# A change to a kernel

A Trainium2 kernel in raw Bass. Each change is traced through the code before it is run; then its result is given, and at the end why.

## The inputs

From the reference program:

~~~python
D_MODEL = 1024
BATCH = 1
SEQ = 1024
DEPTH = 2
CHUNK = 64
N_MEM = 256
EPS = 1e-6
A_HEADS = 8
A_HEAD_DIM = 64
A_WIDTH = A_HEADS * A_HEAD_DIM
IDX_HEADS = 4
IDX_DIM = 64
TOPK_MAX = 256
Q_BLOCK = 128
S5_WIDTH = D_MODEL - A_WIDTH
S5_GROUP = 16
S5_GROUPS = S5_WIDTH // S5_GROUP
S5_STATE = 64
CONV_WIDTH = 3
X_HEADS = 4
X_HEAD_DIM = 128
X_WIDTH = X_HEADS * X_HEAD_DIM
D_FF = 2816
N_EVEN = (DEPTH + 1) // 2
N_ODD = DEPTH // 2
EVEN_SPLIT_SIZES = (A_WIDTH, A_HEAD_DIM, A_HEAD_DIM, IDX_HEADS * IDX_DIM, IDX_DIM, IDX_HEADS, S5_WIDTH)
EVEN_IN = A_WIDTH + 2 * A_HEAD_DIM + IDX_HEADS * IDX_DIM + IDX_DIM + IDX_HEADS + S5_WIDTH
kernel_name = "hybrid_dsa_s5_shortconv_trunk"
~~~

The reference program's inputs, by name, type and shape:

~~~text
x: float32 [1, 1024, 1024]
mem: float32 [1, 256, 1024]
norm_mix: float32 [2, 1024]
norm_x: float32 [2, 1024]
norm_mem: float32 [2, 1024]
norm_ffn: float32 [2, 1024]
even_w_in: float32 [1, 1024, 1476]
even_w_out: float32 [1, 1024, 1024]
a_q_norm: float32 [1, 64]
a_k_norm: float32 [1, 64]
s5_lam_re: float32 [1, 32, 64]
s5_lam_im: float32 [1, 32, 64]
s5_log_step: float32 [1, 32]
s5_b_re: float32 [1, 32, 64, 16]
s5_b_im: float32 [1, 32, 64, 16]
s5_c_re: float32 [1, 32, 16, 64]
s5_c_im: float32 [1, 32, 16, 64]
s5_d: float32 [1, 512]
s5_w_glu: float32 [1, 512, 512]
s5_b_glu: float32 [1, 512]
odd_w_in: float32 [1, 1024, 3072]
odd_conv_w: float32 [1, 3, 1024]
odd_conv_b: float32 [1, 1024]
odd_w_out: float32 [1, 1024, 1024]
x_w_q: float32 [2, 1024, 512]
x_w_kv: float32 [2, 1024, 1024]
x_w_o: float32 [2, 512, 1024]
x_q_norm: float32 [2, 128]
x_k_norm: float32 [2, 128]
f_w_up: float32 [2, 1024, 5632]
f_conv_w: float32 [2, 3, 2816]
f_conv_b: float32 [2, 2816]
f_w_down: float32 [2, 2816, 1024]
~~~

## The kernel

This version passes the check below. Parts that the changes do not touch are left out, as marked.

~~~python
from contextlib import ExitStack
import concourse.bass as bass
from concourse import mybir
F32 = mybir.dt.float32
R32 = mybir.dt.float32r
ACT = mybir.ActivationFunctionType
ALU = mybir.AluOpType
AXX = mybir.AxisListType.X
P = 128
D = 1024
T = 1024
KT = D // P
HALF = 512
# ... lines 14 to 16 left out
AH, AD = 8, 64
IH = 4
S5L = 8
NCH = T // S5L
NG, GC, NS = 32, 16, 64
NPR = NG // 2
# ... lines 23 to 25 left out
FT = FF // P
GRP = 2
NGRP = FT // GRP
OGRP = KT // GRP
EPS = 1e-6
NEG = -1.0e30
VW = AD + IH
TWO_PI = 6.283185307179586
PI_A = 6.28125
PI_B = 0.0019350051879882812
PI_C = TWO_PI - PI_A - PI_B
RAW, WSL = 2, 4
# ... lines 38 to 43 left out
PANEL0, TILE0 = {}, {}
# ... lines 45 to 50 left out
PCOLS = {}
# ... lines 52 to 58 left out
    PCOLS[_n] = _c
    _c += _w
NSMALL = PCOLS["lre"]
NPAR = _c
GROUPED_NORM = {"mlp0": "ffn0", "odd": "mix1", "mlp1": "ffn1"}
NORMS = ["mix0", "x0", "ffn0", "mix1", "x1", "ffn1", "end"]
def norm_base(name, tag):
    before = NORMS[:NORMS.index(tag)]
    if name in ("nb", "diag", "R"):
        return sum(t not in ("x0", "x1") for t in before)
    if name == "x":
        return KT * sum(t != "mix0" for t in before)
# ... lines 71 to 77 stand in the diff
def build(nc, A):
    ctx = ExitStack()
    with ctx:
        sems = {}
        def S(name):
            if name not in sems:
                sems[name] = ctx.enter_context(nc.semaphore(name))
            return sems[name]
# ... lines 86 to 90 left out
        def at(name, shape, dt, offset):
            return nc.alloc_sbuf_tensor_at(name, shape, dt, offset=offset)
        K = 1024
        oX, oGX, oRAW, oWS, oHID = region(32 * K), region(64 * K), region(RAW * 4 * K), region(WSL * 8 * K), region(32 * K)
        oKV, oR, oSQ = region(8 * K), region(4 * K), region(4 * K)
        oT0 = region(4 * (T + 8))
        oT = [oT0] + [region(4 * K) for _ in range(4)]
# ... lines 98 to 101 left out
        X = at("X", [P, KT, T], F32, oX)
        GH = at("GH", [P, KT, T], R32, oGX)
        GL = at("GL", [P, KT, T], R32, oGX + 32 * K)
        RAWS = at("RAWS", [P, RAW, 8, P], F32, oRAW)
# ... lines 106 to 109 left out
        R = at("R", [P, T], F32, oR)
# ... lines 111 to 114 left out
        ident = at("ident", [P, P], F32, oCON)
# ... lines 116 to 125 left out
        cnt = at("cnt", [P, 8], F32, oSM + 64 + 576)
# ... lines 127 to 130 left out
        KK = at("KK", [P, T], F32, oHID + 16 * K)
        IQ = at("IQ", [P, 2, T], F32, oHID + 20 * K)
        IK = at("IK", [P, T], F32, oHID + 28 * K)
# ... lines 134 to 139 stand in the diff
            SC[b] = at(f"SC{b}", [P, (b + 1) * P], F32, o)
            o += 4 * (b + 1) * P
        RL = at("RL", [P, 2, T], F32, o)
        BI = [at(f"BI{i}", [P, T], F32, o + i * 4 * K) for i in range(2)]
# ... lines 144 to 148 left out
        MS = [at(f"MS{i}", [P, T], F32, oT[1 + i]) for i in range(2)]
        PP = [at(f"PP{i}", [P, T], F32, oT[3 + i]) for i in range(2)]
# ... lines 151 to 157 stand in the diff
        WTR = at("WTR", [P, NPR, P], F32, oGX + 32 * K)
        WTI = at("WTI", [P, NPR, P], F32, oGX + 40 * K)
        HR = at("HR", [P, NPR, NCH], F32, oGX + 32 * K)
        HI = at("HI", [P, NPR, NCH], F32, oGX + 40 * K)
        YT = at("YT", [P, 4, S5L, NCH], F32, oGX + 32 * K)
        KS = at("KS", [GC, NG, P], F32, oGX + 48 * K)
        GR = at("GR", [P, NPR, NCH], F32, oGX + 48 * K)
        GI = at("GI", [P, NPR, NCH], F32, oGX + 56 * K)
        YS = at("YS", [P, NG, NCH], F32, oGX + 48 * K)
# ... lines 167 to 174 stand in the diff
        YB = at("YB", [P, 4, T], F32, oT[1])
        ZT = [at(f"ZT{i}", [P, T], F32, oKV + i * 4 * K) for i in range(2)]
        BBR = at("BBR", [P, NPR, GC], F32, oT[0])
        BBI = at("BBI", [P, NPR, GC], F32, oT[0] + 1024)
        BT = at("BT", [P, NPR, GC], F32, oT[0] + 2048)
# ... lines 180 to 192 left out
        PS = nc.alloc_psum_tensor("PS", [P, 8, HALF], F32)
# ... lines 194 to 196 left out
        def bank2(b):
            return PS[:, b:b + 2, :].rearrange("p a b -> p (a b)")
        def par(name, i=0, w=1):
            c = PCOLS[name]
            return PAR[:, c + i:c + i + w]
        UD = nc.dram_tensor("u_bounce", [NG, GC, S5L, NCH], F32, kind="Internal").ap()
        YD = nc.dram_tensor("y_bounce", [NG, GC, S5L, NCH], F32, kind="Internal").ap()
        mm = nc.tensor.matmul
        block = ctx.enter_context(nc.Block())
        @block.sync
# ... lines 207 to 216 stand in the diff
                    sp.wait_ge(S("raw_free"), i * RAW + (s - (RAW - 1)))
                    sp.dma_start(RAWS[:, s, :, :],
                                 rounds[bass.ds(i, 1), s].rearrange("o p k m -> p (o k) m")
                                 ).then_inc(S(f"raw_full{s}"), 16)
        @block.gpsimd
        def _(pool):
            g = nc.gpsimd
            g.memset(ident[:], 0.0).then_inc(S("con"), 1)
            g.memset(ones[:], 1.0).then_inc(S("ones"), 1)
            g.memset(bones[:], 0.0).then_inc(S("con"), 1)
            g.memset(epsc[:, 0:1], EPS).then_inc(S("con"), 1)
            g.memset(epsc[:, 1:2], TWO_PI / 4).then_inc(S("con"), 1)
            g.memset(T0[:], 0.0).then_inc(S("con"), 1)
            pool.wait_ge(S("con"), 5)
            g.affine_select(out=ident[:], in_=ident[:], compare_op=ALU.not_equal, fill=1.0, base=0,
                            pattern=[[-1, P]], channel_multiplier=1).then_inc(S("con"), 1)
# ... lines 233 to 243 stand in the diff
                pool.wait_ge(S("ws_hi"), n + 1)
                g.tensor_tensor(WL[:, s, :, :], RAWS[:, r, :, :], WH[:, s, :, :].bitcast(F32),
                                ALU.subtract).then_inc(S("ws_full"), 1)
                pool.wait_ge(S("ws_full"), n + 1)
                pool.sem_inc(S("raw_free"), 1)
            def split_alone(n):
                pool.wait_ge(S(f"raw_full{n % RAW}"), 16 * (n // RAW + 1))
# ... lines 251 to 284 stand in the diff
            last = NPANEL - (NPANEL - nin) % WSL
            with pool.Fori(nin, last, WSL) as i:
                for s in range(WSL):
                    pool.wait_ge(S(f"raw_full{s % RAW}"), i * (16 // RAW) + 16 * (s // RAW + 1))
                    pool.wait_ge(S("ws_free"), i + (s - WSL + 1))
                    pool.sem_inc(S("split_begun"), 1)
# ... lines 291 to 294 left out
        def _(pe):
            def open_panel(n, it=0):
                pe.wait_ge(S("ws_full"), it + (n + 1))
            def open_acc(t, it=0):
                if not (isinstance(it, int) and t + it < 2):
                    pe.wait_ge(S("acc_free"), it + (t - 1))
            owed = []
            def signal(ins):
                if owed:
                    ins.then_inc(S(owed.pop(0)), 1)
            def settle(t):
                pe.wait_ge(S("acc_full"), t)
                while owed:
                    pe.sem_inc(S(owed.pop(0)), 1)
            def gemm(n, t, hi, lo, kt=KT, k0=0, ready=None, it=0):
# ... lines 310 to 322 left out
                ins.then_inc(S("acc_full"), 1)
            def done_panel():
                owed.append("ws_free")
            def norm_a(tag):
                pe.wait_ge(S("sq"), norm_base("sq", tag) + 1)
                for b in range(NBLK):
                    ins = mm(PS[:, 4, b:b + 1], SQ[:, b * P:(b + 1) * P], ones[:, 0:1], start=True, stop=True)
                ins.then_inc(S("na"), 1)
            def norm_b(tag):
                pe.wait_ge(S("diag"), norm_base("diag", tag) + 1)
# ... lines 333 to 348 stand in the diff
                    n = (b + 1) * P
                    for h in range(IH):
# ... lines 351 to 361 left out
            def memory_sum(l):
                pe.wait_ge(S("me_sq"), l + 1)
                mm(PS[:, 7, 0:M], ones[:], MR[:, 0, :], start=True, stop=True).then_inc(S("me_ss"), 1)
# ... lines 365 to 418 left out
            pe.wait_ge(S("con"), 8)
            pe.wait_ge(S("ones"), 1)
            n0, t0 = PANEL0["in"], TILE0["in"]
            for m in range(12):
                open_panel(n0 + m)
                gemm(n0 + m, t0 + m, GH, GL,
                     ready=(lambda k: pe.wait_ge(S("gx"), k + 1)) if m == 0 else None)
                done_panel()
                if m == 0:
# ... lines 428 to 436 stand in the diff
                    pe.wait_ge(S("q_sq"), j + 1)
                    if j == 0:
# ... lines 439 to 449 left out
            pe.wait_ge(S("w_ready"), 1)
            for i, src in enumerate((WR, WI)):
                for q in range(4):
# ... lines 453 to 456 left out
                        pe.wait_ge(S("q_rms"), 1)
                    for j in range(4):
# ... lines 459 to 465 stand in the diff
                    pe.wait_ge(S("wt_evac"), 5 + q) if rnd == 0 else pe.wait_ge(S("ks_evac"), q + 1)
                    for j in range(4):
# ... lines 468 to 474 left out
            pe.wait_ge(S("us_in"), 8 * 16)
# ... lines 476 to 560 left out
            def grouped(tag, nup, ngrp):
                n0, t0 = PANEL0[tag], TILE0[tag]
                per = nup + 2
                tper = nup + 8
                dn = S("hid")
                def up(n, t, first=False, it=0, tit=0):
                    for j in range(nup):
                        open_panel(n + j, it)
                        gemm(n + j, t + j, GH, GL, it=tit,
                             ready=(lambda k: pe.wait_ge(S("gx"), norm_base("gx", GROUPED_NORM[tag]) + k + 1)) if first and j == 0 else None)
# ... lines 571 to 575 left out
                def down(n, t, buf, hid, it=0, tit=0, hit=0):
# ... lines 577 to 584 left out
                    owed.append("used")
                up(n0, t0, first=True)
# ... lines 587 to 593 stand in the diff
                        up(n1, t1, it=it, tit=tit)
# ... lines 595 to 603 stand in the diff
                    g = 0
                while g < ngrp - 1:
                    up(n1, t1)
                    down(n1 + nup, t1 + nup, g % 2, GRP * (g + 1))
                    n1, t1 = n1 + per, t1 + tper
# ... lines 609 to 676 left out
        def _(act):
            a = nc.scalar
            def gx(tag, k, n=None):
# ... lines 680 to 682 left out
                a.activation(GH[:, k, :], X[:, k, :], ACT.Copy, scale=par(tag, k)).then_inc(S("gh"), 1)
                if k == 0:
                    a.activation(SQ[:], X[:, k, :], ACT.Square).then_inc(S("sqt"), 1)
                else:
                    if k >= 3:
                        act.wait_ge(S("sqa"), norm_base("sqa", tag) + k - 2)
                    a.activation(TT[2 + k % 2][:], X[:, k, :], ACT.Square).then_inc(S("sqt"), 1)
            def norm(tag, both=True):
                act.wait_ge(S("na"), norm_base("na", tag) + 1)
                act.wait_ge(S("con"), 8)
                a.activation(rTa[:], PS[:, 4, 0:NBLK], ACT.Sqrt, bias=epsc[:, 0:1], scale=1.0 / D).then_inc(S("rta"), 1)
                if both:
                    act.wait_ge(S("nb"), norm_base("nb", tag) + 1)
# ... lines 696 to 702 stand in the diff
                    ib = (b - TOPK // P) * IH + h
                    act.wait_ge(S("ix_full"), ib + 1)
                    if ib >= 2:
                        act.wait_ge(S("sc"), ib - 1)
                    a.activation(RL[:, h % 2, 0:n], bank2(4 + 2 * (h % 2))[:, 0:n], ACT.Relu).then_inc(S("rl"), 1)
# ... lines 708 to 718 left out
            a.activation(TT[3][:], bank2(5), ACT.Sqrt, bias=epsc[:, 0:1], scale=1.0 / AD).then_inc(S("k_rms"), 1)
            act.wait_ge(S("q_var"), 1)
            a.activation(fqa[:], fq[:], ACT.Sqrt, bias=epsc[:, 0:1], scale=1.0 / AD).then_inc(S("q_rms"), 1)
# ... lines 722 to 742 stand in the diff
                    a.activation(dst[:, 4 * q:4 * q + 4, :].rearrange("p a b -> p (a b)"), PS[:, 4 + q, :],
                                 ACT.Copy).then_inc(S("wt_evac"), 1)
            for i in range(8):
# ... lines 746 to 749 left out
                dst = KS[:, 2 * pr:2 * pr + 8, :].rearrange("p (a e) b -> p e a b", e=2)[:, e]
                a.activation(dst, PS[0:GC, 4 + q, :].rearrange("p (a b) -> p a b", a=4), ACT.Copy).then_inc(S("ks_evac"), 1)
# ... lines 752 to 758 stand in the diff
                act.wait_ge(S("ys_full"), i + 1)
                pr = rnd * 8 + half * 4
                dst = YS[:, 2 * pr:2 * pr + 8, :].rearrange("p (a e) b -> p e a b", e=2)[:, e]
                a.activation(dst, PS[:, 4 + q, :].rearrange("p (a b) -> p a b", a=4), ACT.Copy).then_inc(S("ys_evac"), 1)
            act.wait_ge(S("ys_evac"), 8)
            for s in range(S5L):
                act.dma_start(YD[:, :, s, :].rearrange("g c j -> c g j"), YS[s * GC:(s + 1) * GC, :, :]).then_inc(S("y_out"), 16)
# ... lines 766 to 768 left out
            for m in range(4):
# ... lines 770 to 772 left out
                a.activation(GH[:, m, :], YB[:, m, :], ACT.Copy).then_inc(S("yb_hi"), 1)
# ... lines 774 to 778 left out
            def exps(i):
# ... lines 780 to 783 left out
                a.activation(PP[i % 2][:, 0:n], MS[i % 2][:, 0:n], ACT.Exp, bias=sm1[:, 2 + i % 2:3 + i % 2],
                             scale=fq[:, i:i + 1], accum_out=sm1[:, 4 + i % 2:5 + i % 2]).then_inc(S("p_exp"), 1)
# ... lines 786 to 856 left out
            def grouped(tag, l, ngrp, nxt):
                hid = S("hh")
                norm(GROUPED_NORM[tag])
                def tile(f, cnt, j, it=0):
                    c = it + cnt
                    if tag == "odd":
                        w2, bias = par("ocw", 16 + f), par("ocb", f)
                    else:
                        c0, c1 = PCOLS[f"fcw{l}"] + 2 * FT, PCOLS[f"fcb{l}"]
                        if isinstance(f, int):
                            w2, bias = PAR[:, c0 + f:c0 + f + 1], PAR[:, c1 + f:c1 + f + 1]
                        else:
                            w2, bias = PAR[:, bass.ds(f + c0, 1)], PAR[:, bass.ds(f + c1, 1)]
                    act.wait_ge(S("sig"), grouped_base("sig", tag) + c + 1)
                    a.activation(TT[1][:], T0[:, 2:T + 2], ACT.Identity, bias=bias, scale=w2).then_inc(S("tap"), 1)
                    if tag != "odd":
                        act.wait_ge(S("conv"), grouped_base("conv", tag) + c + 1)
                        a.activation(TT[1][:], TT[1][:], ACT.Silu).then_inc(S("act"), 1)
                    act.wait_ge(S("h"), grouped_base("h", tag) + c + 1)
                    a.activation(HH[:, j, :], TT[2][:], ACT.Copy).then_inc(hid, 1)
# ... lines 877 to 879 left out
                if pairs > 1:
                    with act.Fori(0, pairs) as i:
                        it = i * (2 * GRP)
# ... lines 883 to 921 left out
        def _(dve):
            v = nc.vector
            chain = [0]
            def link(ins):
                chain[0] += 1
                ins.then_inc(S("dve_chain"), 1)
                dve.wait_ge(S("dve_chain"), chain[0])
# ... lines 929 to 939 left out
            def norm(tag, both=True):
                dve.wait_ge(S("rta"), norm_base("rta", tag) + 1)
                v.reciprocal(rT[:], rTa[:]).then_inc(S("rt"), 1)
# ... lines 943 to 948 left out
            def sq_done(tag):
                dve.wait_ge(S("sqa"), norm_base("sqa", tag) + KT - 1)
                dve.sem_inc(S("sq"), 1)
# ... lines 952 to 955 left out
            dve.wait_ge(S("con"), 8)
            norm("mix0")
# ... lines 958 to 967 stand in the diff
            def take_query(m):
                p = evac(t0 + 3 + m)
                v.tensor_copy(Q[:, m, :], p).then_inc(S("q_copy"), 1)
# ... lines 971 to 977 stand in the diff
                                ALU.mult).then_inc(S("vv"), 1)
            dve.wait_ge(S("vv"), NBLK)
            dve.wait_ge(S("acc_free"), t0 + 4)
            dve.sem_inc(S("v_evac"), 1)
            B0 = TOPK // P
            for b in range(B0, NBLK):
                n = (b + 1) * P
                for h in range(IH):
# ... lines 986 to 990 left out
                    else:
                        dve.wait_ge(S("sc"), ib)
                        v.scalar_tensor_tensor(SC[b][:], RL[:, h % 2, 0:n], iw, SC[b][:], ALU.mult,
                                               ALU.add).then_inc(S("sc"), 1)
# ... lines 995 to 999 left out
            def search(r):
                for b in range(B0, NBLK):
                    ins = v.tensor_scalar(JK[b][:], SC[b][:], col(cand, b).bitcast(F32), 0.0, ALU.is_ge,
                                          ALU.add, accum_out=col(cnt, b))
                link(ins)
                if r == 0:
                    link(v.tensor_scalar(thr[:, 0:NB], cnt[:, 0:NB], TOPK - 0.5, -1.0, ALU.is_lt, ALU.mult))
                    link(v.tensor_scalar(cand[:, 0:NB], thr[:, 0:NB], 1 << 30, None, ALU.bitwise_xor))
                    return
                link(v.tensor_scalar(bit[:, 0:NB], cnt[:, 0:NB], TOPK - 0.5, float(1 << (31 - r)), ALU.is_ge, ALU.mult))
                if r < 31:
                    v.scalar_tensor_tensor(cand[:, 0:NB], thr[:, 0:NB], 1 << (30 - r), bit[:, 0:NB], ALU.bitwise_xor,
                                           ALU.bitwise_xor)
                link(v.tensor_tensor(thr[:, 0:NB], thr[:, 0:NB], bit[:, 0:NB], ALU.bitwise_xor))
            step = 0
# ... lines 1015 to 1022 left out
            dve.sem_inc(S("acc_free"), 1)
# ... lines 1024 to 1029 left out
            for m in range(4):
                p = evac(t0 + 8 + m)
                if m == 1:
                    dve.wait_ge(S("k_rms"), 1)
                    v.reciprocal(TT[2][:], TT[3][:]).then_inc(S("k_r"), 1)
# ... lines 1035 to 1039 left out
                v.tensor_tensor(UP[m % 2][:].rearrange("p s j -> p j s"), p.rearrange("p (j s) -> p j s", s=S5L),
                                R[:].rearrange("p (j s) -> p j s", s=S5L), ALU.mult).then_inc(S("u_evac"), 1)
                dve.wait_ge(S("u_evac"), m + 1)
                dve.sem_inc(S("acc_free"), 1)
                for _ in range(2):
                    search(step)
                    step += 1
# ... lines 1047 to 1111 stand in the diff
            for _ in range(3):
                cmul(nxt_[0], nxt_[1], cur[0], cur[1], cur[0], cur[1], sv(15))
                cur, nxt_ = nxt_, cur
            w = 1
            while w < NCH:
                sh = [P, NPR, w]
                b3 = lambda x: x.rearrange("p (n o) -> p n o", o=1).broadcast_to(sh)
# ... lines 1119 to 1132 left out
            dve.sem_inc(S("ks_d"), 1)
            dve.wait_ge(S("bu_full"), 2)
            dve.wait_ge(S("mm_in"), 8 * 16)
# ... lines 1136 to 1142 left out
            mul(f2(GI), xi, f2(TBR))
            sub(f2(GI), f2(GI), f2(TM))
            for gg in (GR, GI):
# ... lines 1146 to 1151 stand in the diff
            dve.sem_inc(S("ring_back"), 1)
            t0 = TILE0["glu"]
            for m in range(4):
# ... lines 1155 to 1160 left out
                dve.sem_inc(S("acc_free"), 1)
# ... lines 1162 to 1164 left out
                v.tensor_tensor(GL[:, 4 + m, :], z[:], GH[:, 4 + m, :].bitcast(F32), ALU.subtract).then_inc(S("yb"), 1)
# ... lines 1166 to 1228 left out
                    dve.sem_inc(S("acc_free"), 1)
# ... lines 1230 to 1255 left out
                dve.sem_inc(S("acc_free"), 1)
# ... lines 1257 to 1261 left out
                dve.sem_inc(S("acc_free"), 1)
# ... lines 1263 to 1273 left out
                dve.sem_inc(S("acc_free"), 1)
# ... lines 1275 to 1282 left out
                dve.sem_inc(S("acc_free"), 1)
# ... lines 1284 to 1329 left out
            def grouped(tag, l, nup, ngrp, nxt):
                norm(GROUPED_NORM[tag])
                dve.wait_ge(S("R"), norm_base("R", GROUPED_NORM[tag]) + 1)
# ... lines 1333 to 1336 left out
                tper = nup + 8
                def taps(f):
                    if tag == "odd":
                        return par("ocw", f), par("ocw", 8 + f)
                    c0 = PCOLS[f"fcw{l}"]
# ... lines 1342 to 1348 stand in the diff
                    if tag == "odd":
                        v.tensor_tensor(TT[3][:], p, TT[4][:], ALU.mult).then_inc(S("acc_free"), 1)
                        p = evac(t + 1, tit)
                        dve.wait_ge(S("acc_free"), tit + (t + 1))
                        v.tensor_tensor(T0[:, 2:T + 2], p, TT[3][:], ALU.mult).then_inc(S("sig"), 1)
                    else:
                        v.tensor_tensor(T0[:, 2:T + 2], p, R[:], ALU.mult).then_inc(S("sig"), 1)
                    dve.wait_ge(S("sig"), grouped_base("sig", tag) + c + 1)
                    dve.sem_inc(S("acc_free"), 1)
                    dve.wait_ge(S("tap"), grouped_base("tap", tag) + c + 1)
                    v.scalar_tensor_tensor(TT[1][:], T0[:, 1:T + 1], w1, TT[1][:], ALU.mult, ALU.add).then_inc(S("c1"), 1)
                    dve.wait_ge(S("c1"), grouped_base("c1", tag) + c + 1)
                    v.scalar_tensor_tensor(TT[1][:], T0[:, 0:T], w0, TT[1][:], ALU.mult, ALU.add).then_inc(S("conv"), 1)
                    p = evac(t + nup // GRP - 1, tit)
                    v.tensor_tensor(TT[2][:], p, R[:], ALU.mult).then_inc(S("acc_free"), 1)
                    last = "act" if tag != "odd" else "conv"
                    dve.wait_ge(S(last), grouped_base(last, tag) + c + 1)
                    dve.wait_ge(S("acc_free"), tit + (t + nup // GRP))
# ... lines 1367 to 1378 stand in the diff
                pairs = (ngrp - 1) // 2
                t1 = t0 + nup
                if pairs > 1:
                    with dve.Fori(0, pairs) as i:
                        it, tit = i * (2 * GRP), i * (2 * tper)
                        for q in range(2):
# ... lines 1385 to 1391 stand in the diff
                else:
                    g = 0
# ... lines 1394 to 1400 stand in the diff
                if nxt:
                    residual(t1, nxt, None)
# ... lines 1403 to 1413 left out
            dve.sem_inc(S("me_free"), 1)
# ... lines 1415 to 1427 left out
def kernel(**inputs):
# ... lines 1429 to 1432 left out
    I = {k: np.ascontiguousarray(a) for k, a in inputs.items()}
    panels = []
# ... lines 1435 to 1447 left out
    wv = np.concatenate([v, iw], axis=1).reshape(KT, P, VW).transpose(1, 0, 2)
# ... lines 1449 to 1481 left out
    par = np.zeros((P, NPAR), np.float32)
# ... lines 1483 to 1486 left out
        for nm, src in (("mix", "norm_mix"), ("x", "norm_x"), ("mem", "norm_mem"), ("ffn", "norm_ffn")):
# ... lines 1488 to 1520 left out
~~~

## The check

Each version is built for the chip and then run in the instruction-level simulator with its race detector on. The run must end, and the outputs must be finite and agree with the reference within bounds. A version can fail by a data race, a semaphore race, a deadlock, NaN or inf, wrong values, a read of memory that it has not written, or a refusal by the build. The simulator fills memory that was never written with NaN and refuses most reads of bytes that still belong to an earlier tile.

## Change 1, to the kernel above

~~~diff
--- before.py
+++ after.py
@@ -71,7 +71,7 @@
     return len(before) * {"gh": KT, "sqt": KT, "gx": KT, "sqa": KT - 1}.get(name, 1)
 def grouped_base(name, tag):
     if name == "used":
-        return 1 + {"mlp0": 0, "odd": NGRP, "mlp1": NGRP + OGRP}[tag]
+        return {"mlp0": 1, "odd": 1 + NGRP, "mlp1": 2 + NGRP + OGRP}[tag]
     if name == "act":
         return {"mlp0": 0, "mlp1": FT}[tag]
     return {"mlp0": 0, "odd": FT, "mlp1": FT + KT}[tag]
@@ -134,6 +134,7 @@
         WVR = at("WVR", [P, 8, VW], F32, oKV)
         WVH = at("WVH", [P, 8, VW], R32, oKV + 2176)
         WVL = at("WVL", [P, 8, VW], R32, oKV + 2 * 2176)
+        VF = at("VF", [VW, T], F32, oT[1])
         VV = at("VV", [P, NBLK, VW], F32, oR + 4608)
         SC, o = {}, oX
         for b in range(TOPK // P, NBLK):
@@ -151,7 +152,12 @@
         PT = [at(f"PT{i}", [P, T], F32, [oKV, oKV + 4 * K][i]) for i in range(2)]
         UP = [at(f"UP{i}", [P, S5L, NCH], F32, oT[1 + 3 * i]) for i in range(2)]
         US = at("US", [P, NG, NCH], F32, oGX)
-        S5P = at("S5P", [P, NPAR - NSMALL], F32, oR)
+        oS5 = oX + 25344
+        S5P = at("S5P", [P, NPAR - NSMALL], F32, oS5)
+        PW = at("PW", [P, 2, 9, NPR], F32, oS5 + 4 * (NPAR - NSMALL))
+        SV = at("SV", [P, 24, NPR], F32, oS5 + 4 * (NPAR - NSMALL) + 1152)
+        T9A = at("T9A", [P, NPR, 9, GC], F32, oWS + 18432)
+        T9B = at("T9B", [P, NPR, 9, GC], F32, oGX + 48 * K)
         WR = at("WR", [P, NPR, S5L, GC], F32, oGX + 16 * K)
         WI = at("WI", [P, NPR, S5L, GC], F32, oGX + 24 * K)
         MM = at("MM", [P, NG, P], F32, oGX + 16 * K)
@@ -167,8 +173,6 @@
         CPR = at("CPR", [P, NPR, 9, GC], F32, oWS)
         CPI = at("CPI", [P, NPR, 9, GC], F32, oWS + 9216)
         TM = at("TM", [P, NPR, NCH], F32, oWS + 18432)
-        PW = at("PW", [P, 2, 9, NPR], F32, oWS + 26624)
-        SV = at("SV", [P, 24, NPR], F32, oWS + 27776)
         TBR = at("TBR", [P, NPR, NCH], F32, oT[1])
         TBI = at("TBI", [P, NPR, NCH], F32, oT[3])
         D0 = at("D0", [P, NPR, NCH], F32, oKV)
@@ -207,10 +211,11 @@
         def _(sp):
             sp.dma_start(PAR[:], A["par"][:, 0:NSMALL]).then_inc(S("par_in"), 16)
             for k in range(KT):
+                if k in (0, 3):
+                    i = k // 3
+                    sp.dma_start(RAWS[:, i, :, :], A["panels"][i]).then_inc(S(f"raw_full{i}"), 16)
                 sp.dma_start(X[:, k, :], A["xT"][k * P:(k + 1) * P, :]).then_inc(S(f"x_in{k // 2}"), 16)
             sp.dma_start(WVR[:], A["wv"]).then_inc(S("wv_in"), 16)
-            for i in range(RAW):
-                sp.dma_start(RAWS[:, i, :, :], A["panels"][i]).then_inc(S(f"raw_full{i}"), 16)
             rounds = A["panels"].rearrange("(n r) p k m -> n r p k m", r=RAW)
             with sp.Fori(1, NPANEL // RAW) as i:
                 for s in range(RAW):
@@ -233,11 +238,6 @@
             for e in range(2):
                 pool.wait_ge(S("con"), 6 + e)
                 g.memset(bones[e * 64:(e + 1) * 64, e * 64:(e + 1) * 64], 1.0).then_inc(S("con"), 1)
-            pool.wait_ge(S("con"), 8)
-            pool.wait_ge(S("wv_in"), 16)
-            g.tensor_copy(WVH[:], WVR[:]).then_inc(S("wv_hi"), 1)
-            pool.wait_ge(S("wv_hi"), 1)
-            g.tensor_tensor(WVL[:], WVR[:], WVH[:].bitcast(F32), ALU.subtract).then_inc(S("wv"), 1)
             def split(n, s):
                 r = s % RAW
                 g.tensor_copy(WH[:, s, :, :], RAWS[:, r, :, :]).then_inc(S("ws_hi"), 1)
@@ -251,34 +251,30 @@
                 if n >= WSL:
                     pool.wait_ge(S("ws_free"), n - WSL + 1)
                 split(n, n % WSL)
+            pool.wait_ge(S("con"), 8)
             nin = PANEL0["glu"]
             for n in range(nin):
                 split_alone(n)
+                if n == 1:
+                    pool.wait_ge(S("wv_in"), 16)
+                    g.tensor_copy(WVH[:], WVR[:]).then_inc(S("wv_hi"), 1)
+                    pool.wait_ge(S("wv_hi"), 1)
+                    g.tensor_tensor(WVL[:], WVR[:], WVH[:].bitcast(F32), ALU.subtract).then_inc(S("wv"), 1)
             chain = [0]
             def link(ins):
                 chain[0] += 1
                 ins.then_inc(S("pool_chain"), 1)
                 pool.wait_ge(S("pool_chain"), chain[0])
-            def cmul(orr, oi, ar, ai, br, bi, t):
-                link(g.tensor_tensor(t, ai, bi, ALU.mult))
-                link(g.tensor_tensor(orr, ar, br, ALU.mult))
-                link(g.tensor_tensor(orr, orr, t, ALU.subtract))
-                link(g.tensor_tensor(t, ai, br, ALU.mult))
-                link(g.tensor_tensor(oi, ar, bi, ALU.mult))
-                link(g.tensor_tensor(oi, oi, t, ALU.add))
             pool.wait_ge(S("b_bar"), 1)
-            bsh = [P, NPR, GC]
-            cb = lambda x: x.rearrange("p (n o) -> p n o", o=1).broadcast_to(bsh)
-            pp = lambda nm: S5P[:, PCOLS[nm] - NSMALL:PCOLS[nm] - NSMALL + NPR * GC].rearrange("p (n c) -> p n c", c=GC)
-            for s in range(S5L):
-                k = S5L - 1 - s
-                cmul(WR[:, :, s, :], WI[:, :, s, :], cb(PW[:, 0, k, :]), cb(PW[:, 1, k, :]), BBR[:], BBI[:], TM[:, :, 0:GC])
-            pool.sem_inc(S("w_ready"), 1)
-            for k in range(9):
-                cmul(CPR[:, :, k, :], CPI[:, :, k, :], cb(PW[:, 0, k, :]), cb(PW[:, 1, k, :]), pp("cre"), pp("cim"),
-                     TM[:, :, 0:GC])
-            link(g.tensor_scalar(CPI[:], CPI[:], -1.0, 0.0, ALU.mult, ALU.add))
-            pool.sem_inc(S("cp_ready"), 1)
+            pool.wait_ge(S("acc_full"), TILE0["in"] + 12)
+            sh9 = [P, NPR, 9, GC]
+            k4 = lambda i: PW[:, i].rearrange("p k (n o) -> p n k o", o=1).broadcast_to(sh9)
+            c4 = lambda nm: S5P[:, PCOLS[nm] - NSMALL:PCOLS[nm] - NSMALL + NPR * GC].rearrange(
+                "p (n o c) -> p n o c", o=1, c=GC).broadcast_to(sh9)
+            link(g.tensor_tensor(T9B[:], k4(1), c4("cim"), ALU.mult))
+            link(g.tensor_tensor(CPR[:], k4(0), c4("cre"), ALU.mult))
+            link(g.tensor_tensor(CPR[:], CPR[:], T9B[:], ALU.subtract))
+            pool.sem_inc(S("cp_re"), 1)
             pool.wait_ge(S("wt_full"), 8)
             g.memset(MM[:], 0.0).then_inc(S("mm_zero"), 1)
             pool.wait_ge(S("ring_back"), 1)
@@ -333,16 +329,23 @@
                 for h in range(2):
                     ins = mm(PS[:, 5 + h, :], ones[:], TT[4][:, h * HALF:(h + 1) * HALF], start=True, stop=True)
                 ins.then_inc(S("nb"), 1)
-            pe.sem_inc(S("used"), 1)
             NIB = NBLK - TOPK // P
             def values():
                 pe.wait_ge(S("wv"), 1)
+                pe.wait_ge(S("R"), 1)
+                for k in range(KT):
+                    for x, w in ((GH, WVH), (GL, WVH), (GH, WVL)):
+                        for h in range(2):
+                            ins = mm(PS[0:VW, 5 + h, :], w[:, k, :], x[:, k, h * HALF:(h + 1) * HALF],
+                                     start=(k == 0 and w is WVH and x is GH), stop=(k == KT - 1 and w is WVL))
+                            if k == 0:
+                                signal(ins)
+                ins.then_inc(S("vw_raw"), 1)
+            def turn_values():
+                pe.wait_ge(S("vw_copy"), 1)
                 for b in range(NBLK):
-                    for k in range(KT):
-                        for x, w in ((GH, WVH), (GL, WVH), (GH, WVL)):
-                            ins = mm(PS[:, 5 + b // 4, (b % 4) * VW:(b % 4 + 1) * VW], x[:, k, b * P:(b + 1) * P],
-                                     w[:, k, :], start=(k == 0 and w is WVH and x is GH),
-                                     stop=(k == KT - 1 and w is WVL))
+                    ins = nc.tensor.transpose(PS[:, 5 + b // 4, (b % 4) * VW:(b % 4 + 1) * VW],
+                                              VF[:, b * P:(b + 1) * P], ident[0:VW, 0:VW])
                 ins.then_inc(S("vw_full"), 1)
             def indexer():
                 for b in range(NBLK - NIB, NBLK):
@@ -428,9 +431,11 @@
                     norm_a("mix0")
                 if m == 1:
                     norm_b("mix0")
+                if m == 2:
+                    values()
                 if m == 3:
-                    pe.wait_ge(S("vw_go"), 1)
-                    values()
+                    turn_values()
+                if m == 4:
                     indexer()
                 if 4 <= m <= 7:
                     j = m - 4
@@ -459,7 +464,8 @@
                         ins = nc.tensor.transpose(PS[:, b, j * P:(j + 1) * P],
                                                   src[:, 4 * q + j, :, :].rearrange("p s c -> p (s c)"), ident[:])
                     ins.then_inc(S("wt_full"), 1)
-            pe.wait_ge(S("cp_ready"), 1)
+            pe.wait_ge(S("cp_re"), 1)
+            pe.wait_ge(S("cp_im"), 1)
             for rnd in range(2):
                 for q in range(4):
                     e, half = q // 2, q % 2
@@ -587,7 +593,7 @@
                 pairs = (ngrp - 1) // 2
                 n1, t1 = n0 + nup, t0 + nup
                 if pairs > 1:
-                    settle(t1)
+                    owed.append("used")
                     with pe.Fori(0, pairs) as i:
                         it, tit = i * (2 * per), i * (2 * tper)
                         hit = i * (2 * GRP)
@@ -595,9 +601,7 @@
                         down(n1 + nup, t1 + nup, 0, GRP, it, tit, hit)
                         up(n1 + per, t1 + tper, it=it, tit=tit)
                         down(n1 + per + nup, t1 + tper + nup, 1, 2 * GRP, it, tit, hit)
-                        pe.wait_ge(S("acc_full"), tit + (t1 + 2 * tper))
-                        while owed:
-                            pe.sem_inc(S(owed.pop(0)), 1)
+                        assert owed == ["ws_free", "used"]
                     g = 2 * pairs
                     n1, t1 = n1 + g * per, t1 + g * tper
                 else:
@@ -696,7 +700,21 @@
                     a.activation(R[:], bank2(5), ACT.Copy).then_inc(S("R"), 1)
             for k in range(KT):
                 gx("mix0", k)
+            act.wait_ge(S("gx"), KT)
+            act.wait_ge(S("sqt"), KT)
+            act.dma_start(S5P[:], A["par"][:, NSMALL:NPAR]).then_inc(S("s5p"), 16)
             norm("mix0")
+            act.wait_ge(S("s5p"), 16)
+            o = PCOLS["lstep"] - NSMALL
+            a.activation(SV[:, 0, :], S5P[:, o:o + NPR], ACT.Exp).then_inc(S("delta"), 1)
+            act.wait_ge(S("logmag"), 1)
+            a.activation(SV[:, 3, :], SV[:, 1, :], ACT.Exp).then_inc(S("mag"), 1)
+            a.activation(SV[:, 4, :], SV[:, 1, :], ACT.Exp, scale=float(S5L)).then_inc(S("mag"), 1)
+            act.wait_ge(S("angle"), 1)
+            a.activation(SV[:, 8, :], SV[:, 5, :], ACT.Sin).then_inc(S("sincos"), 1)
+            a.activation(SV[:, 9, :], SV[:, 7, :], ACT.Sin).then_inc(S("sincos"), 1)
+            act.wait_ge(S("vw_raw"), 1)
+            a.activation(VF[:], bank2(5)[0:VW], ACT.Copy).then_inc(S("vw_copy"), 1)
             for b in range(TOPK // P, NBLK):
                 n = (b + 1) * P
                 for h in range(IH):
@@ -722,21 +740,11 @@
             for m in range(4):
                 act.wait_ge(S("u_evac"), m + 1)
                 act.dma_start(UD[8 * m:8 * (m + 1)].rearrange("g c s j -> (g c) s j"), UP[m % 2][:]).then_inc(S(f"u_out{m % 2}"), 16)
-            act.dma_start(S5P[:], A["par"][:, NSMALL:NPAR]).then_inc(S("s5p"), 16)
             act.wait_ge(S("u_out0"), 32)
             act.wait_ge(S("u_out1"), 32)
             act.wait_ge(S("acc_full"), TILE0["in"] + 12)
             for s in range(S5L):
-                act.dma_start(US[s * GC:(s + 1) * GC, :, :], UD[:, :, s, :].rearrange("g c j -> c g j")).then_inc(S("us_in"), 16)
-            act.wait_ge(S("s5p"), 16)
-            o = PCOLS["lstep"] - NSMALL
-            a.activation(SV[:, 0, :], S5P[:, o:o + NPR], ACT.Exp).then_inc(S("delta"), 1)
-            act.wait_ge(S("logmag"), 1)
-            a.activation(SV[:, 3, :], SV[:, 1, :], ACT.Exp).then_inc(S("mag"), 1)
-            a.activation(SV[:, 4, :], SV[:, 1, :], ACT.Exp, scale=float(S5L)).then_inc(S("mag"), 1)
-            act.wait_ge(S("angle"), 1)
-            a.activation(SV[:, 8, :], SV[:, 5, :], ACT.Sin).then_inc(S("sincos"), 1)
-            a.activation(SV[:, 9, :], SV[:, 7, :], ACT.Sin).then_inc(S("sincos"), 1)
+                act.dma_start(US[(S5L - 1 - s) * GC:(S5L - s) * GC, :, :], UD[:, :, s, :].rearrange("g c j -> c g j")).then_inc(S("us_in"), 16)
             for i, dst in enumerate((WTR, WTI)):
                 for q in range(4):
                     act.wait_ge(S("wt_full"), 4 * i + q + 1)
@@ -752,7 +760,7 @@
             act.wait_ge(S("ks_d"), 1)
             act.wait_ge(S("mm_zero"), 1)
             for s in range(S5L):
-                act.dma_start(MM[s * GC:(s + 1) * GC, :, s * GC:P], KS[:, :, 0:P - s * GC]).then_inc(S("mm_in"), 16)
+                act.dma_start(MM[(S5L - 1 - s) * GC:(S5L - s) * GC, :, s * GC:P], KS[:, :, 0:P - s * GC]).then_inc(S("mm_in"), 16)
             for i in range(8):
                 rnd, q = i // 4, i % 4
                 e, half = q // 2, q % 2
@@ -958,10 +966,71 @@
             def evac(t, it=0):
                 dve.wait_ge(S("acc_full"), it + (t + 1))
                 return acc(t)
+            sp_ = lambda nm, w: S5P[:, PCOLS[nm] - NSMALL:PCOLS[nm] - NSMALL + w]
+            lre, lim = sp_("lre", NPR), sp_("lim", NPR)
+            sv = lambda i: SV[:, i, :]
+            mul = lambda o, x, y: link(v.tensor_tensor(o, x, y, ALU.mult))
+            add = lambda o, x, y: link(v.tensor_tensor(o, x, y, ALU.add))
+            sub = lambda o, x, y: link(v.tensor_tensor(o, x, y, ALU.subtract))
+            cos, sin = sv(9), sv(8)
+            pr_, pi_ = PW[:, 0], PW[:, 1]
+            def cmul(orr, oi, ar, ai, br, bi, t):
+                mul(t, ai, bi)
+                mul(orr, ar, br)
+                sub(orr, orr, t)
+                mul(t, ai, br)
+                mul(oi, ar, bi)
+                add(oi, oi, t)
+            pp = lambda nm: sp_(nm, NPR * GC).rearrange("p (n c) -> p n c", c=GC)
+            def s5_angle():
+                dve.wait_ge(S("s5p"), 16)
+                dve.wait_ge(S("delta"), 1)
+                v.tensor_tensor(sv(1), lre, sv(0), ALU.mult).then_inc(S("logmag"), 1)
+                mul(sv(2), lim, sv(0))
+                link(v.tensor_scalar(sv(6), sv(2), 1.0 / TWO_PI, 12582912.0, ALU.mult, ALU.add))
+                link(v.tensor_scalar(sv(6), sv(6), -12582912.0, None, ALU.add))
+                link(v.scalar_tensor_tensor(sv(5), sv(6), -PI_A, sv(2), ALU.mult, ALU.add))
+                link(v.scalar_tensor_tensor(sv(5), sv(6), -PI_B, sv(5), ALU.mult, ALU.add))
+                link(v.scalar_tensor_tensor(sv(5), sv(6), -PI_C, sv(5), ALU.mult, ALU.add))
+                link(v.tensor_scalar(sv(5), sv(5), 3.1415925, -3.1415925, ALU.min, ALU.max))
+                link(v.tensor_scalar(sv(7), sv(5), -1.0, None, ALU.mult))
+                link(v.tensor_tensor(sv(7), sv(7), sv(5), ALU.max))
+                v.tensor_scalar(sv(7), sv(7), -1.0, TWO_PI / 4, ALU.mult, ALU.add).then_inc(S("angle"), 1)
+            def s5_powers():
+                dve.wait_ge(S("mag"), 2)
+                dve.wait_ge(S("sincos"), 2)
+                link(v.memset(pr_[:, 0, :], 1.0))
+                link(v.memset(pi_[:, 0, :], 0.0))
+                mul(pr_[:, 1, :], sv(3), cos)
+                mul(pi_[:, 1, :], sv(3), sin)
+                link(v.tensor_scalar(sv(10), pr_[:, 1, :], -1.0, None, ALU.add))
+                mul(sv(11), lre, lre)
+                mul(sv(12), lim, lim)
+                add(sv(11), sv(11), sv(12))
+                link(v.reciprocal(sv(11), sv(11)))
+                mul(sv(12), sv(10), lre)
+                mul(sv(13), pi_[:, 1, :], lim)
+                add(sv(12), sv(12), sv(13))
+                mul(sv(12), sv(12), sv(11))
+                mul(sv(13), pi_[:, 1, :], lre)
+                mul(sv(14), sv(10), lim)
+                sub(sv(13), sv(13), sv(14))
+                mul(sv(13), sv(13), sv(11))
+                for k, w in ((1, 1), (2, 2), (4, 4)):
+                    b3 = lambda x: x[:, k:k + 1, :].broadcast_to([P, w, NPR])
+                    cmul(pr_[:, k + 1:k + 1 + w, :], pi_[:, k + 1:k + 1 + w, :], pr_[:, 1:1 + w, :], pi_[:, 1:1 + w, :],
+                         b3(pr_), b3(pi_), BT[:, 0:w, 0:NPR])
+                bsh = [P, NPR, GC]
+                cb = lambda x: x.rearrange("p (n o) -> p n o", o=1).broadcast_to(bsh)
+                cmul(BBR[:], BBI[:], cb(sv(12)), cb(sv(13)), pp("bre"), pp("bim"), BT[:])
+                dve.sem_inc(S("b_bar"), 1)
             t0 = TILE0["in"]
             for m in range(2):
                 p = evac(t0 + m)
                 v.tensor_copy(IQ[:, m, :], p).then_inc(S("acc_free"), 1)
+                if m == 0:
+                    s5_angle()
+            s5_powers()
             dve.wait_ge(S("R"), 1)
             p = evac(t0 + 2)
             v.tensor_tensor(IK[:], p, R[:], ALU.mult).then_inc(S("acc_free"), 1)
@@ -971,7 +1040,6 @@
                 dve.wait_ge(S("q_copy"), m + 1)
                 dve.sem_inc(S("acc_free"), 1)
             take_query(0)
-            dve.sem_inc(S("vw_go"), 1)
             dve.wait_ge(S("vw_full"), 1)
             for b in range(NBLK):
                 v.tensor_scalar(VV[:, b, :], PS[:, 5 + b // 4, (b % 4) * VW:(b % 4 + 1) * VW], rT[:, b:b + 1], None,
@@ -1047,65 +1115,16 @@
             dve.wait_ge(S("q_rms"), 1)
             link(v.reciprocal(fqa[:], fqa[:]))
             link(v.scalar_tensor_tensor(f3(fq), f3(fqa), AD ** -0.5, bc(rT), ALU.mult, ALU.mult))
-            dve.wait_ge(S("s5p"), 16)
-            sp_ = lambda nm, w: S5P[:, PCOLS[nm] - NSMALL:PCOLS[nm] - NSMALL + w]
-            lre, lim = sp_("lre", NPR), sp_("lim", NPR)
-            sv = lambda i: SV[:, i, :]
-            mul = lambda o, x, y: link(v.tensor_tensor(o, x, y, ALU.mult))
-            add = lambda o, x, y: link(v.tensor_tensor(o, x, y, ALU.add))
-            sub = lambda o, x, y: link(v.tensor_tensor(o, x, y, ALU.subtract))
-            dve.wait_ge(S("delta"), 1)
-            v.tensor_tensor(sv(1), lre, sv(0), ALU.mult).then_inc(S("logmag"), 1)
-            mul(sv(2), lim, sv(0))
-            link(v.tensor_scalar(sv(6), sv(2), 1.0 / TWO_PI, 12582912.0, ALU.mult, ALU.add))
-            link(v.tensor_scalar(sv(6), sv(6), -12582912.0, None, ALU.add))
-            link(v.scalar_tensor_tensor(sv(5), sv(6), -PI_A, sv(2), ALU.mult, ALU.add))
-            link(v.scalar_tensor_tensor(sv(5), sv(6), -PI_B, sv(5), ALU.mult, ALU.add))
-            link(v.scalar_tensor_tensor(sv(5), sv(6), -PI_C, sv(5), ALU.mult, ALU.add))
-            link(v.tensor_scalar(sv(5), sv(5), 3.1415925, -3.1415925, ALU.min, ALU.max))
-            link(v.tensor_scalar(sv(7), sv(5), -1.0, None, ALU.mult))
-            link(v.tensor_tensor(sv(7), sv(7), sv(5), ALU.max))
-            v.tensor_scalar(sv(7), sv(7), -1.0, TWO_PI / 4, ALU.mult, ALU.add).then_inc(S("angle"), 1)
-            dve.wait_ge(S("mag"), 2)
-            dve.wait_ge(S("sincos"), 2)
-            cos, sin = sv(9), sv(8)
-            pr_, pi_ = PW[:, 0], PW[:, 1]
-            link(v.memset(pr_[:, 0, :], 1.0))
-            link(v.memset(pi_[:, 0, :], 0.0))
-            mul(pr_[:, 1, :], sv(3), cos)
-            mul(pi_[:, 1, :], sv(3), sin)
-            link(v.tensor_scalar(sv(10), pr_[:, 1, :], -1.0, None, ALU.add))
-            mul(sv(11), lre, lre)
-            mul(sv(12), lim, lim)
-            add(sv(11), sv(11), sv(12))
-            link(v.reciprocal(sv(11), sv(11)))
-            mul(sv(12), sv(10), lre)
-            mul(sv(13), pi_[:, 1, :], lim)
-            add(sv(12), sv(12), sv(13))
-            mul(sv(12), sv(12), sv(11))
-            mul(sv(13), pi_[:, 1, :], lre)
-            mul(sv(14), sv(10), lim)
-            sub(sv(13), sv(13), sv(14))
-            mul(sv(13), sv(13), sv(11))
-            def cmul(orr, oi, ar, ai, br, bi, t):
-                mul(t, ai, bi)
-                mul(orr, ar, br)
-                sub(orr, orr, t)
-                mul(t, ai, br)
-                mul(oi, ar, bi)
-                add(oi, oi, t)
-            for k, w in ((1, 1), (2, 2), (4, 4)):
-                b3 = lambda x: x[:, k:k + 1, :].broadcast_to([P, w, NPR])
-                cmul(pr_[:, k + 1:k + 1 + w, :], pi_[:, k + 1:k + 1 + w, :], pr_[:, 1:1 + w, :], pi_[:, 1:1 + w, :],
-                     b3(pr_), b3(pi_), BT[:, 0:w, 0:NPR])
-            bsh = [P, NPR, GC]
-            cb = lambda x: x.rearrange("p (n o) -> p n o", o=1).broadcast_to(bsh)
-            pp = lambda nm: sp_(nm, NPR * GC).rearrange("p (n c) -> p n c", c=GC)
-            cmul(BBR[:], BBI[:], cb(sv(12)), cb(sv(13)), pp("bre"), pp("bim"), BT[:])
-            dve.sem_inc(S("b_bar"), 1)
-            while step < 32:
-                search(step)
-                step += 1
+            k4 = lambda i, n: PW[:, i, 0:n, :].rearrange("p k (n o) -> p n k o", o=1).broadcast_to([P, NPR, n, GC])
+            c4 = lambda x, n: x.rearrange("p n (o c) -> p n o c", o=1).broadcast_to([P, NPR, n, GC])
+            cmul(WR[:], WI[:], k4(0, 8), k4(1, 8), c4(BBR[:], 8), c4(BBI[:], 8), T9A[:, :, 0:8, :])
+            dve.sem_inc(S("w_ready"), 1)
+            mul(T9A[:], k4(1, 9), c4(pp("cre"), 9))
+            mul(CPI[:], k4(0, 9), c4(pp("cim"), 9))
+            link(v.scalar_tensor_tensor(CPI[:], CPI[:], -1.0, T9A[:], ALU.mult, ALU.subtract))
+            dve.sem_inc(S("cp_im"), 1)
+            dve.wait_ge(S("u_out0"), 32)
+            dve.wait_ge(S("u_out1"), 32)
             link(v.memset(TBR[:, :, 0:1], 1.0))
             link(v.memset(TBI[:, :, 0:1], 0.0))
             cur, nxt_ = (sv(9), sv(8)), (sv(16), sv(17))
@@ -1146,6 +1165,9 @@
                 link(v.tensor_tensor_scan(f2(gg), f2(D0), f2(gg), 0.0, ALU.mult, ALU.add))
             cmul(f2(HR), f2(HI), f2(GR), f2(GI), f2(TBR), f2(TBI), f2(TM))
             dve.sem_inc(S("h_ready"), 1)
+            while step < 32:
+                search(step)
+                step += 1
             for m in range(4):
                 dve.wait_ge(S("yb_hi"), m + 1)
                 v.tensor_tensor(GL[:, m, :], YB[:, m, :], GH[:, m, :].bitcast(F32), ALU.subtract).then_inc(S("yb_split"), 1)
@@ -1342,7 +1364,10 @@
                     if isinstance(f, int):
                         return PAR[:, c0 + f:c0 + f + 1], PAR[:, c0 + FT + f:c0 + FT + f + 1]
                     return PAR[:, bass.ds(f + c0, 1)], PAR[:, bass.ds(f + (c0 + FT), 1)]
-                def tile(f, cnt, j, t, it=0, tit=0, used=None):
+                def add_tile(t, m, tit=0):
+                    p = evac(t + m, tit)
+                    v.tensor_tensor(X[:, m, :], X[:, m, :], p, ALU.add).then_inc(S("acc_free"), 1)
+                def tile(f, cnt, j, t, it=0, tit=0, used=None, meanwhile=None):
                     c = it + cnt
                     w0, w1 = taps(f)
                     p = evac(t, tit)
@@ -1367,12 +1392,13 @@
                     if used is not None:
                         dve.wait_ge(S("used"), grouped_base("used", tag) + used)
                     v.tensor_tensor(TT[2][:], TT[2][:], TT[1][:], ALU.mult).then_inc(S("h"), 1)
+                    if meanwhile is not None:
+                        add_tile(meanwhile, 0, tit)
                     dve.wait_ge(S("hh"), grouped_base("hh", tag) + c + 1)
                     v.tensor_tensor(HL[:, j, :], TT[2][:], HH[:, j, :].bitcast(F32), ALU.subtract).then_inc(S("hid"), 1)
                 def down(t, tit=0):
-                    for m in range(KT):
-                        p = evac(t + m, tit)
-                        v.tensor_tensor(X[:, m, :], X[:, m, :], p, ALU.add).then_inc(S("acc_free"), 1)
+                    for m in range(1, KT):
+                        add_tile(t, m, tit)
                 step = nup // GRP
                 for j in range(GRP):
                     tile(j, j, j, t0 + step * j)
@@ -1385,7 +1411,7 @@
                             for j in range(GRP):
                                 c = GRP * (q + 1) + j
                                 tile(it + c, c, c % (2 * GRP), t1 + q * tper + step * j, it, tit,
-                                     used=i * 2 + q)
+                                     used=i * 2 + q, meanwhile=t1 + q * tper + nup if j == GRP - 1 else None)
                             down(t1 + q * tper + nup, tit)
                     g = 2 * pairs
                     t1 += g * tper
@@ -1394,7 +1420,8 @@
                 while g < ngrp - 1:
                     for j in range(GRP):
                         c = GRP * (g + 1) + j
-                        tile(c, c, c % (2 * GRP), t1 + step * j, used=g if g >= 1 else None)
+                        tile(c, c, c % (2 * GRP), t1 + step * j, used=g if g >= 1 else None,
+                             meanwhile=t1 + nup if j == GRP - 1 else None)
                     down(t1 + nup)
                     t1 += tper
                     g += 1
~~~

### Trace

1. Hunks in order.
   - `grouped_base("used")`: new bases.
   - `VF` at oT[1]; `S5P`, `PW`, `SV` move to oX+25344; `T9A` at oWS+18432, `T9B` at oGX+48K.
   - Sync queue: raw panels 0 and 1 load among the X loads.
   - Pool: the WV split moves after panel 1; Pool keeps only `CPR`, new `cp_re`.
   - PE: initial `used` increment removed; `values` writes PS[0:68, 5..6]; `turn_values` transposes; `indexer` moves to m == 4; `cp_re` and `cp_im` waits; `settle` becomes `owed.append("used")`.
   - ACT: S5P load, exponentials and sines move up; VF copy; US and MM row blocks reversed.
   - DVE: S5 arithmetic moves up; W and `CPI` move here; searches move after `h_ready`; `add_tile` and `meanwhile`.

2. The `used` counts. FT = 22, NGRP = 11, OGRP = 4.
   - For mlp0, pairs = (11-1)//2 = 5, so the loop path adds one `used` before the loop, and 11 downs follow: total 12.
   - odd has pairs = 1, so no extra, base 1+11 = 12, and 4 downs give 16. mlp1 adds its extra, base 17 = 2+11+4.
   - Group g+1 reuses the slot of group g-1 and needs g downs. DVE waits base + (2i+q), hence 1+g. At i=0, q=0 it asks for 1, which PE issues in the first loop `up`, before anything that depends on that tile.
   - The counts agree at first, middle (i=2, q=1: 6) and last (i=4, q=1: 10).

3. Does the loop carry `owed` correctly? Before it, `up` leaves `ws_free`, then "used" is appended. The body ends in `down`, whose visible tail appends "used" after its panels. The assertion matches that state, so each iteration starts as the first did. The increments ride on matmuls, and the Trainium skill's tensor-engine page says matmuls complete in program order, so they still follow the reads they release.

4. `meanwhile`. In group g+1's last tile DVE waits for down tile 0 of group g. PE's down waits hid ≥ GRP*(g+1), which is groups 0..g, all signalled before this tile. The last up tile was already freed by the `TT[2]` multiply, and `hid` of the present tile is not needed by that down. Index t1+q*tper+nup equals the `down` argument, and `down` starts at m = 1. No tile is added twice and no cycle forms.

5. Early DVE, ACT and PE order. Could they deadlock?
   - DVE copies tile 0 (acc_free 1), then waits `s5p`, `delta`. ACT reaches `delta` after norm, which needs `nb`; PE issues `nb` after gemm 1, and tiles 0 and 1 need no acc_free.
   - PE gemm 2 needs acc_free 1, present. `values` waits `wv` (Pool after panel 1) and `R` (ACT norm). Neither depends on PE past m = 1.
   - DVE gives `logmag` and `angle`; ACT gives `mag` 2 and `sincos` 2; DVE gives acc_free 2, then 3. PE finishes `values`, gemm 3, waits `vw_copy`; ACT copies after `vw_raw`.
   - gemm 4 needs acc_free 3, from IK. DVE's take_query(0) needs tile 3, done. The chain runs.

6. PSUM in `values`. Banks 5 and 6 held the norm broadcast, read by ACT into R; PE waits `R` ≥ 1. Each h has its own bank, started once at k = 0. Lines `turn_values` / `vw_copy` order the overwriting transposes after ACT's read. Output is [128, 68] from VF[0:68, 128] with ident[0:68, 0:68], fp32 throughout; 4*68 = 272 columns fit a bank. DVE waits `vw_full`. The `rT` scale per token is unchanged, so VV keeps its values.

7. VF at oT[1]: earlier ACT squares use TT[2], TT[3] and norm uses TT[4]. UP[0] later overwrites oT[1], but DVE has waited `vw_full` by then, after PE's reads.

8. S5P over X. SC b=2..7 take 512*(3+4+5+6+7+8) = 16896 bytes; RL adds 8192, ending at 25088 < 25344. BI fits in the same 8192. S5P columns: 3*16 + 4*256 + 32 = 1104, so 4416 bytes: end 29760; PW 1152: 30912; SV 1536: 32448 ≤ 32768. X tiles 6 and 7 must be dead: ACT waits gx 8 and sqt 8 before the DMA, which covers copies, squares and the low-part subtraction. SC shares X and is read until attention, so reloading X before then would already destroy scores.

9. Do W and CP writes hit live panels? DVE's WR and WI (oGX+16K..32K), T9A (oWS+18432..27648) and CPI follow evac(t0+11), so acc_full 12 is met and all input matmuls are complete. Pool waits the same count for T9B and CPR. KS overwrites T9B only after `cp_re`, PE, then ACT. Pool resumes weight splits after `ring_back`.

10. Values of W and C. k4 is [P,16,n,16], three free dimensions, as c4. WR block p now has power p, where it had 7-p. US block p holds time 7-p, so power 7-(7-p) = p matches. MM rows for time s also move to block 7-s, columns unchanged. CPI = -(re*cim) - im*cre equals the old negated sum; CPR is re*cre - im*cim.

11. TBR/TBI at oT[1]..oT[4] over UP: DVE waits u_out0 32 and u_out1 32, two DMAs of 16 each, full counts. ACT issues those before anything that needs DVE. TM shares T9A, both DVE, linked.

12. BBR now lives in oT[0] from `s5_powers` until PE's `ks_full` matmuls, after W is made, have read it. Printed code in between touches oT[1..4], R, X and other regions, none of them oT[0]. The query-square lines are left out, so their buffer cannot be checked.

13. Late searches: SC, thr, cand and cnt persist, and `while step < 32` still ends before attention. JK's address is left out. Before the change it already coexisted with UP, S5P and the input gemm. PE and ACT do not wait for the scores in the S5 part. The printed lines show no conflict.

14. Sync queue: panel i still fills RAWS slot i once with raw_full{i} = 16. WVR is loaded before `wv_in`, and Pool's con 8 wait precedes all splits.

15. Weighing: counts, PSUM hand-overs, byte ends and the reversal all agree. The riskiest new access is the S5P DMA over X, closed by `act.wait_ge(S("gx"), KT)` and the `sqt` wait. The residual doubt is unprinted users of oT[0] and JK's place. The forecast is a pass.

Verdict before the run: it passes the check (chance of passing: 73 in 100).

### Result

The version passed the check.

## Why change 1 passed

A near version failed with a data race:

~~~text
RaceCondition: Single-core race (core 0)
WRITE(TBR_133) without proper synchronization with prior op READ(UP0_110) that updates u_out0 to 32, but this WRITE only waited on u_out0 >= 16. The prior op is SDMA packets on HWDGE queue of Activation (qActDynamicHW) engines 0,1,2,3,4,5,6,7,8,9,10,11,12,13,14,15 (#3 on engine 0).
Prior Instruction I-8403 : ACT DMACopy wait:S[u_evac]>=3 out=[dt.float32@u_bounce_set+262144:[[1024, 128], [1, 1024]]] in=[dt.float32@UP0_110_set:[[1024, 128], [1, 1024]]] queue=qActDynamicHW mode=Copy oob_is_err=True cce_op=AluOpType.bypass single_packet=False ant_dge_precooked=True  update:S[u_out0]+=16
[cut]
~~~

From that version to this one:

~~~diff
--- before.py
+++ after.py
@@ -1124,4 +1124,6 @@
             link(v.scalar_tensor_tensor(CPI[:], CPI[:], -1.0, T9A[:], ALU.mult, ALU.subtract))
             dve.sem_inc(S("cp_im"), 1)
+            dve.wait_ge(S("u_out0"), 32)
+            dve.wait_ge(S("u_out1"), 32)
             link(v.memset(TBR[:, :, 0:1], 1.0))
             link(v.memset(TBI[:, :, 0:1], 0.0))
~~~

The easiest place to break is the DVE memset of `TBR`, because `TBR` and `UP[0]` both start at `oT[1]`. ACT's DMAs for m = 0 and 2 read `UP[0]`, and each adds 16 to `u_out0`.

In the earlier kernel DVE was covered indirectly. It waited on `delta`, and ACT raised `delta` only after `act.wait_ge(S("u_out0"), 32)` and the same wait on `u_out1`. Here `delta` is raised before any `UP` DMA exists, so that cover is gone. `acc_full`, `w_ready` and the `dve_chain` links say nothing about these DMAs.

The new lines `dve.wait_ge(S("u_out0"), 32)` and `dve.wait_ge(S("u_out1"), 32)` stand just before the memset. The near version differs only by lacking them. Its message names `WRITE(TBR_133)` against `READ(UP0_110)`, the DMA with `wait:S[u_evac]>=3`, hence m = 2, and reports that only `u_out0 >= 16` had been waited on.

The deciding rule is from the Trainium skill's page on DMA: only the full count shows that a DMA has finished. Two DMAs make 32. The `u_out1` wait does the same for `UP[1]` at `oT[4]`, which `TBI` overlaps; no run shown isolates it. The simulator pass does not prove the chip run (not run).

The trace in hindsight. The forecast was right. Step 11 decided it: it paired the `TBR`/`TBI` overlap with both waits at 32, though it did not say that moving `delta` had removed the old cover.

Step 11 is false where it says "ACT issues those before anything that needs DVE". Each of those DMAs follows `act.wait_ge(S("u_evac"), m + 1)`, which DVE increments. There is still no cycle, since DVE has made all four increments before it waits.

Steps 3 and 4 leaned on left-out lines of PE's `down`, step 12 on the left-out query squares, and step 13 on the left-out place of `JK`. The pass settles the doubts about `oT[0]` and `JK` for the simulator only.

To carry over. When a semaphore producer such as `delta` is moved earlier, list the DMA completions that its old position implied, and check that each later write over those buffers is still covered by a wait for the full count, its own or an indirect one.
